# A change to a kernel

A Trainium2 kernel in Tile for eight cores. Each change is traced through the code before it is run; then its result is given, and at the end why.

## The reference

~~~python
import math
import jax, jax.numpy as jnp
from jax import lax
import numpy as np
D_MODEL = 1024
BATCH = 1
SEQ = 2048
DEPTH = 1
EXPAND = 2
D_INNER = EXPAND * D_MODEL
D_SB = D_INNER // 2
D_SSD = D_INNER - D_SB
SB_HEAD_DIM = 64
SB_HEADS = D_SB // SB_HEAD_DIM
SB_BLOCK = 128
SSD_HEAD_DIM = 64
SSD_HEADS = D_SSD // SSD_HEAD_DIM
SSD_GROUPS = 2
SSD_STATE = 128
SSD_CHUNK = 128
CONV_W = 4
CONV_DIM = D_SSD + 2 * SSD_GROUPS * SSD_STATE
D_IN_PROJ = 4 * D_SB + D_SSD + CONV_DIM + SSD_HEADS
EPS = 1e-6
kernel_name = "hymba_stickbreaking_ssd_layer"
def rmsnorm(x, w):
    xf = x.astype(jnp.float32)
    y = xf * lax.rsqrt(jnp.mean(xf * xf, axis=-1, keepdims=True) + EPS)
    return (y * w.astype(jnp.float32)).astype(x.dtype)
def causal_depthwise_conv(u, w, b):
    l = u.shape[1]
    up = jnp.pad(u, ((0, 0), (CONV_W - 1, 0), (0, 0)))
    out = b
    for i in range(CONV_W):
        out = out + up[:, i:i + l] * w[i]
    return out
def stick_breaking_attention(q, k, v):
    b, l, h, d = q.shape
    nb = l // SB_BLOCK
    scale = 1.0 / math.sqrt(d)
    qb = q.astype(jnp.float32).reshape(b, nb, SB_BLOCK, h, d).transpose(1, 0, 2, 3, 4)
    kf = k.astype(jnp.float32)
    vf = v.astype(jnp.float32)
    key_pos = jnp.arange(l)
    def block(args):
        qi, i = args
        z = jnp.einsum('bqhd,bkhd->bhqk', qi, kf) * scale
        q_pos = i * SB_BLOCK + jnp.arange(SB_BLOCK)
        mask = key_pos[None, :] < q_pos[:, None]
        log_keep = jnp.where(mask, jax.nn.log_sigmoid(-z), 0.0)
        rest = lax.cumsum(log_keep, axis=3, reverse=True) - log_keep
        w = jnp.where(mask, jnp.exp(jax.nn.log_sigmoid(z) + rest), 0.0)
        return jnp.einsum('bhqk,bkhd->bqhd', w, vf)
    o = lax.map(block, (qb, jnp.arange(nb)))
    return o.transpose(1, 0, 2, 3, 4).reshape(b, l, h, d)
def ssd_chunked(xh, dt, a, Bm, Cm):
    b, l, h, p = xh.shape
    g, n = Bm.shape[2], Bm.shape[3]
    hpg = h // g
    c = l // SSD_CHUNK
    Q = SSD_CHUNK
    x = (xh.astype(jnp.float32) * dt[..., None]).reshape(b, c, Q, g, hpg, p)
    dA = (dt * a).reshape(b, c, Q, g, hpg).transpose(0, 1, 3, 4, 2)
    Bc = Bm.astype(jnp.float32).reshape(b, c, Q, g, n)
    Cc = Cm.astype(jnp.float32).reshape(b, c, Q, g, n)
    a_cs = jnp.cumsum(dA, axis=-1)
    seg = a_cs[..., :, None] - a_cs[..., None, :]
    tri = jnp.tril(jnp.ones((Q, Q), dtype=bool))
    Lmat = jnp.exp(jnp.where(tri, seg, -jnp.inf))
    cb = jnp.einsum('bctgn,bcsgn->bcgts', Cc, Bc)
    wts = cb[:, :, :, None] * Lmat
    y_diag = jnp.einsum('bcgkts,bcsgkp->bctgkp', wts, x)
    decay_to_end = jnp.exp(a_cs[..., -1:] - a_cs)
    states = jnp.einsum('bcsgn,bcgks,bcsgkp->bcgkpn', Bc, decay_to_end, x)
    chunk_decay = jnp.exp(a_cs[..., -1])
    def step(carry, inp):
        st, dec = inp
        return carry * dec[..., None, None] + st, carry
    init = jnp.zeros((b, g, hpg, p, n), jnp.float32)
    _, states_in = lax.scan(step, init, (jnp.moveaxis(states, 1, 0), jnp.moveaxis(chunk_decay, 1, 0)))
    states_in = jnp.moveaxis(states_in, 0, 1)
    y_off = jnp.einsum('bctgn,bcgkpn,bcgkt->bctgkp', Cc, states_in, jnp.exp(a_cs))
    return (y_diag + y_off).reshape(b, l, h, p)
def hybrid_layer(x, norm_w, w_in, q_norm_w, k_norm_w, conv_w, conv_b, dt_bias,
                 A_log, D_skip, sb_norm_w, ssd_norm_w, w_out):
    b, l, _ = x.shape
    hn = rmsnorm(x, norm_w)
    proj = hn @ w_in
    i1 = D_SB; i2 = 2 * D_SB; i3 = 3 * D_SB; i4 = 4 * D_SB
    i5 = i4 + D_SSD; i6 = i5 + CONV_DIM
    q, k, v, z_sb, z_ssd, xBC, dt_raw = jnp.split(proj, [i1, i2, i3, i4, i5, i6], axis=-1)
    q = rmsnorm(q.reshape(b, l, SB_HEADS, SB_HEAD_DIM), q_norm_w)
    k = rmsnorm(k.reshape(b, l, SB_HEADS, SB_HEAD_DIM), k_norm_w)
    v = v.reshape(b, l, SB_HEADS, SB_HEAD_DIM)
    o_sb = stick_breaking_attention(q, k, v).reshape(b, l, D_SB).astype(x.dtype)
    y_sb = rmsnorm(o_sb * jax.nn.silu(z_sb), sb_norm_w)
    xBC = jax.nn.silu(causal_depthwise_conv(xBC, conv_w, conv_b))
    xs, Bm, Cm = jnp.split(xBC, [D_SSD, D_SSD + SSD_GROUPS * SSD_STATE], axis=-1)
    xs = xs.reshape(b, l, SSD_HEADS, SSD_HEAD_DIM)
    dt = jax.nn.softplus(dt_raw.astype(jnp.float32) + dt_bias.astype(jnp.float32))
    a = -jnp.exp(A_log.astype(jnp.float32))
    y = ssd_chunked(xs, dt, a,
                    Bm.reshape(b, l, SSD_GROUPS, SSD_STATE),
                    Cm.reshape(b, l, SSD_GROUPS, SSD_STATE))
    y = y + D_skip.astype(jnp.float32)[:, None] * xs.astype(jnp.float32)
    y = y.reshape(b, l, D_SSD).astype(x.dtype)
    y_ssd = rmsnorm(y * jax.nn.silu(z_ssd), ssd_norm_w)
    mixed = jnp.concatenate([y_sb, y_ssd], axis=-1)
    return x + mixed @ w_out
def setup_float32(seed: int = 0) -> dict:
    key = jax.random.key(0)
    ks = jax.random.split(key, 14)
    f32 = jnp.float32
    x = jax.random.normal(ks[0], (BATCH, SEQ, D_MODEL), f32)
    norm_w = 1.0 + 0.02 * jax.random.normal(ks[1], (DEPTH, D_MODEL), f32)
    w_in = jax.random.normal(ks[2], (DEPTH, D_MODEL, D_IN_PROJ), f32) * D_MODEL ** -0.5
    q_norm_w = 1.0 + 0.02 * jax.random.normal(ks[3], (DEPTH, SB_HEAD_DIM), f32)
    k_norm_w = 1.0 + 0.02 * jax.random.normal(ks[4], (DEPTH, SB_HEAD_DIM), f32)
    conv_w = jax.random.normal(ks[5], (DEPTH, CONV_W, CONV_DIM), f32) * CONV_W ** -0.5
    conv_b = 0.01 * jax.random.normal(ks[6], (DEPTH, CONV_DIM), f32)
    u = jax.random.uniform(ks[7], (DEPTH, SSD_HEADS), f32)
    dt0 = jnp.exp(u * (math.log(0.1) - math.log(0.001)) + math.log(0.001))
    dt_bias = dt0 + jnp.log(-jnp.expm1(-dt0))
    A_log = jnp.log(jax.random.uniform(ks[8], (DEPTH, SSD_HEADS), f32, minval=1.0, maxval=16.0))
    D_skip = 1.0 + 0.02 * jax.random.normal(ks[9], (DEPTH, SSD_HEADS), f32)
    sb_norm_w = 1.0 + 0.02 * jax.random.normal(ks[10], (DEPTH, D_SB), f32)
    ssd_norm_w = 1.0 + 0.02 * jax.random.normal(ks[11], (DEPTH, D_SSD), f32)
    w_out = jax.random.normal(ks[12], (DEPTH, D_INNER, D_MODEL), f32) * D_INNER ** -0.5
    return {"x": x, "norm_w": norm_w, "w_in": w_in, "q_norm_w": q_norm_w,
            "k_norm_w": k_norm_w, "conv_w": conv_w, "conv_b": conv_b,
            "dt_bias": dt_bias, "A_log": A_log, "D_skip": D_skip,
            "sb_norm_w": sb_norm_w, "ssd_norm_w": ssd_norm_w, "w_out": w_out}
def reference_float32(x, norm_w, w_in, q_norm_w, k_norm_w, conv_w, conv_b, dt_bias,
              A_log, D_skip, sb_norm_w, ssd_norm_w, w_out):
    for layer in range(DEPTH):
        x = hybrid_layer(x, norm_w[layer], w_in[layer], q_norm_w[layer], k_norm_w[layer],
                         conv_w[layer], conv_b[layer], dt_bias[layer], A_log[layer],
                         D_skip[layer], sb_norm_w[layer], ssd_norm_w[layer], w_out[layer])
    return x
_drawn_inputs = setup_float32
def setup_float32(seed=0):
    import zlib
    import numpy as np
    out = dict(_drawn_inputs(seed))
    spreads = {}
    factors = {'q_norm_w': 8.0,
     'k_norm_w': 8.0,
     'conv_b': 7.279,
     'D_skip': 7.032,
     'sb_norm_w': 5.843,
     'ssd_norm_w': 5.686}
    for name, (base, spread) in spreads.items():
        noise = np.random.default_rng([zlib.crc32(name.encode()), seed]).standard_normal(out[name].shape)
        drawn = base * np.exp(spread * noise) if base else spread * noise
        out[name] = __import__('jax').numpy.asarray(drawn.astype(out[name].dtype))
    for name, factor in factors.items():
        out[name] = (out[name] * factor).astype(out[name].dtype)
    return out
def setup_inputs():
    return {k: jnp.asarray(v).astype(jnp.bfloat16) for k, v in setup_float32(0).items()}
def reference(**inputs):
    out = reference_float32(**{k: v.astype(jnp.float32) for k, v in inputs.items()})
    return jax.tree.map(lambda v: v.astype(jnp.bfloat16), out)
~~~

## The kernel

This version passes the check below. Parts that the changes do not touch are left out, as marked.

~~~python
from concourse import bass, mybir
F32 = mybir.dt.float32
BF = mybir.dt.bfloat16
AF = mybir.ActivationFunctionType
ALU = mybir.AluOpType
AX = mybir.AxisListType
EPS = 1e-6
NEG = -29952.0
def input_shard_spec():
    return {}
def hi16(ap):
    names = " ".join("abcd"[i] for i in range(len(ap.shape) - 2))
    v = ap.bitcast(BF)
    return v.rearrange(f"p {names} (f two) -> p {names} f two", two=2)[..., 1]
def kernel(tc, ins, outs):
# ... lines 16 to 26 left out
    with es, nc.allow_non_contiguous_dma(reason="small parameter loads"):
        cst = es.enter_context(tc.tile_pool(name="cst", bufs=1))
        per = es.enter_context(tc.tile_pool(name="per", bufs=1))
        ps = es.enter_context(tc.tile_pool(name="ps", bufs=1, space=PS))
        early = ExitStack()
        spp = early.enter_context(tc.tile_pool(name="spp", bufs=1))
        def mmt(name, dt=F32, tag="mm", bufs=2):
            return ps.tile([128, 512 if dt == F32 else 1024], dt, name=name, tag=tag, bufs=bufs)
        st = per.tile([128, 2, 2, 1024], BF, name="st", tag="st", bufs=1)
        xo = st[:, 0]
        nc.sync.dma_start(out=xo[:, 0, :], in_=x[0, bass.ds(pid * 128, 128), :])
        nc.scalar.dma_start(out=xo[:, 1, :], in_=x[0, bass.ds(pid_act * 128 + 1024, 128), :])
        xr = per.tile([128, 2, 1024], BF, name="xr")
        ident = cst.tile([128, 128], BF, name="ident")
        nc.gpsimd.memset(ident[:], 0.0)
        nc.gpsimd.affine_select(out=ident[:], in_=ident[:], compare_op=ALU.not_equal, fill=1.0, base=0, pattern=[[-1, 128]], channel_multiplier=1)
        mhalf = cst.tile([128, 8], F32, name="mhalf")
        nc.vector.memset(mhalf[:], -0.5)
        nw = cst.tile([128, 8], BF, name="nw")
        nc.sync.dma_start(out=nw[:], in_=ins["norm_w"][0, :].rearrange("(k p) -> p k", p=128))
        W1 = per.tile([128, 8, 386], BF, name="W1", tag="W1", bufs=1)
        W2 = per.tile([128, 8, 256], BF, name="W2", tag="W2", bufs=1)
        W3 = per.tile([128, 8, 384], BF, name="W3", tag="W3", bufs=1)
        grp = pid // 4
        def wload(dst, off):
            n = dst.shape[2]
            return nc.sync.dma_start(out=dst, in_=w_in[0, :, bass.ds(off, n)].rearrange("(k p) c -> p k c", p=128))
        for s in range(3):
            wload(W1[:, :, s * 128:(s + 1) * 128], pid * 128 + s * 1024)
        wload(W1[:, :, 384:386], pid * 2 + 6656)
        qkw = cst.tile([128, 2], BF, name="qkw")
        hp = cst.tile([128, 3, 2], BF, name="hp")
        cw = cst.tile([128, 3, 5], BF, name="cw")
        onw = cst.tile([128, 16], BF, name="onw")
        def rsq(dst, src, scale, n):
            nc.gpsimd.tensor_scalar(out=dst, in0=src, scalar1=scale, scalar2=EPS, op0=ALU.mult, op1=ALU.add)
            nc.gpsimd.tensor_tensor(out=dst, in0=dst, in1=mhalf[:, 0:n], op=ALU.pow)
        def late_loads(behind):
            ld = []
            for h in range(2):
                ld.append(nc.sync.dma_start(out=qkw[h * 64:h * 64 + 64, 0:1], in_=ins["q_norm_w"][0, :].rearrange("(p o) -> p o", o=1)))
                ld.append(nc.sync.dma_start(out=qkw[h * 64:h * 64 + 64, 1:2], in_=ins["k_norm_w"][0, :].rearrange("(p o) -> p o", o=1)))
            for i, nm in enumerate(("dt_bias", "A_log", "D_skip")):
                ld.append(nc.sync.dma_start(out=hp[:, i, :], in_=ins[nm][0:1, bass.ds(pid * 2, 2)].to_broadcast([128, 2])))
            ld.append(wload(W3[:, :, 0:128], pid * 128 + 5120))
            ld.append(wload(W3[:, :, 128:256], grp * 128 + 6144))
            ld.append(wload(W3[:, :, 256:384], grp * 128 + 6400))
            for i, off in enumerate((pid * 128, grp * 128 + 1024, grp * 128 + 1280)):
                ld.append(nc.sync.dma_start(out=cw[:, i, 0:4], in_=ins["conv_w"][0, :, bass.ds(off, 128)].rearrange("w p -> p w")))
                ld.append(nc.sync.dma_start(out=cw[:, i, 4:5], in_=ins["conv_b"][0, bass.ds(off, 128)].rearrange("(p o) -> p o", o=1)))
            for s in range(2):
                ld.append(wload(W2[:, :, s * 128:(s + 1) * 128], pid * 128 + (3 + s) * 1024))
            for Q in range(4):
                ld.append(nc.sync.dma_start(out=xr[64 * (Q % 2):64 * (Q % 2) + 64, Q // 2, :], in_=x[0, bass.ds(pid * 64 + Q * 512, 64), :]))
            ld.append(nc.sync.dma_start(out=onw[:, 0:8], in_=ins["sb_norm_w"][0, :].rearrange("(k p) -> p k", p=128)))
            ld.append(nc.sync.dma_start(out=onw[:, 8:16], in_=ins["ssd_norm_w"][0, :].rearrange("(k p) -> p k", p=128)))
            for i in ld:
                tc.add_manual_dep(i.ins, behind.ins.name, mybir.DependencyInfo(mybir.DependencyClass.Sync, mybir.DependencyReason.DATA), reason="behind the all-gather")
        hT = [per.tile([128, 8, 8, 128], BF, name=f"hT{p}", tag="big", bufs=2) for p in range(2)]
        hown = [st[:, 1, p, :].rearrange("p (k t) -> p k t", k=8) for p in range(2)]
        for p in range(2):
            ssx = cst.tile([128, 1], F32, name=f"ssx{p}")
            hn = spp.tile([128, 1024], BF, name="hn", tag="hn", bufs=2)
            nc.scalar.activation(hn[:], xo[:, p, :], AF.Square, accum_out=ssx[:])
            rx = cst.tile([128, 1], F32, name=f"rx{p}")
            rsq(rx[:], ssx[:], 1.0 / 1024, 1)
            nc.vector.tensor_scalar(out=hn[:], in0=xo[:, p, :], scalar1=rx[:], scalar2=None, op0=ALU.mult)
            tpp = mmt("tpx", BF)
            for k in range(8):
                nc.tensor.transpose(tpp[:, k * 128:(k + 1) * 128], hn[:, k * 128:(k + 1) * 128], ident[:])
            hw = nc.vector.tensor_tensor(out=hown[p], in0=tpp[:].rearrange("p (k t) -> p k t", k=8),
                                         in1=nw[:].unsqueeze(2).to_broadcast([128, 8, 128]), op=ALU.mult)
            with tc.collective(replica_groups=groups, shared_outs=[hT[p][:]], sems=1) as cc:
                (rs,) = cc.sems
                inc = cc.remote_dma_broadcast_einops(hT[p][:].rearrange("p r k t -> p r (k t)"), st[:, 1, p, :], remote_sem=rs, repeat="R p f -> S p R f")
                cc.wait_inc(rs, inc, acquire=[hT[p][:]])
        def h_tile(T, k):
            return hT[T // 8][:, T % 8, k, :]
        late_loads(hw)
        ones = cst.tile([128, 128], BF, name="ones")
        nc.vector.memset(ones[:], 1.0)
        nones = cst.tile([128, 128], BF, name="nones")
        nc.vector.memset(nones[:], -1.0)
        ntri = cst.tile([128, 128], BF, name="ntri")
        nc.gpsimd.affine_select(out=ntri[:], in_=nones[:], compare_op=ALU.is_gt, fill=0.0, base=0, pattern=[[-1, 128]], channel_multiplier=1)
        zero = cst.tile([128, 128], BF, name="zero")
        nc.vector.memset(zero[:], 0.0)
        sbmask = cst.tile([128, 128], BF, name="sbmask")
        nc.gpsimd.affine_select(out=sbmask[:], in_=zero[:], compare_op=ALU.is_gt, fill=NEG, base=0, pattern=[[1, 128]], channel_multiplier=-1)
        sdmask = cst.tile([128, 128], BF, name="sdmask")
        nc.gpsimd.affine_select(out=sdmask[:], in_=zero[:], compare_op=ALU.is_ge, fill=NEG, base=0, pattern=[[1, 128]], channel_multiplier=-1)
        onesf = cst.tile([128, 128], F32, name="onesf")
        nc.vector.memset(onesf[:], 1.0)
        triuf = cst.tile([128, 128], F32, name="triuf")
        nc.gpsimd.affine_select(out=triuf[:], in_=onesf[:], compare_op=ALU.is_ge, fill=0.0, base=0, pattern=[[1, 128]], channel_multiplier=-1)
        triu = cst.tile([128, 128], BF, name="triu")
        nc.vector.tensor_copy(triu[:], triuf[:])
        qz = [per.tile([128, 2048], BF, name=f"qz{h}") for h in range(2)]
        for h in range(2):
            nc.vector.memset(qz[h][64 - 64 * h:128 - 64 * h, :], 0.0)
        kT = per.tile([128, 2048], BF, name="kT")
        v = per.tile([128, 16, 128], BF, name="v")
        dtr = per.tile([128, 16, 2], F32, name="dtr")
        wqk = cst.tile([128, 1], F32, name="wqk")
        nc.vector.tensor_scalar(out=wqk[:], in0=qkw[:, 0:1], scalar1=qkw[:, 1:2], scalar2=0.125, op0=ALU.mult, op1=ALU.mult)
        def proj_qkv(T):
# ... lines 133 to 149 stand in the diff
            nc.tensor.transpose(tq[:, 128:256], qf[:, 128:256], ident[:])
            sl = slice(T * 128, T * 128 + 128)
            for h in range(2):
# ... lines 153 to 158 stand in the diff
            for J in range(Q + 1):
                for h in range(2):
                    if J == Q:
                        Et[Q, J, h] = per.tile([128, 1280], BF, name=f"E{Q}{J}{h}")[:]
                    elif Q == 3:
                        Et[Q, J, h] = e3[:, 2 * J + h, :]
                    else:
                        Et[Q, J, h] = per.tile([128, 2048], BF, name=f"E{Q}{J}{h}")[:]
        DOFF = [0, 512, 896, 1152]
        def evw(Q, J, h, b):
            if J == Q:
# ... lines 170 to 270 stand in the diff
            r = nc.scalar.activation(*a, **kw)
            after(r, last_sp[0])
            return r
        def gates(Q):
            z4 = zh[:, 4 * Q:4 * Q + 4, :]
            th = lat.tile([128, 4, 256], BF, name="th", tag="th", bufs=2)
            actx(th[:], z4, AF.Tanh)
            nc.vector.scalar_tensor_tensor(out=z4, in0=th[:], scalar=1.0, in1=z4, op0=ALU.add, op1=ALU.mult)
        grecv = [[lat.tile([128, 8, 2, 64], BF, name=f"gr{i}{p}") for p in range(2)] for i in range(2)]
        def exchange(i, Q, gsend):
            dst = grecv[i][Q // 2][:, :, Q % 2, :]
            with tc.collective(replica_groups=groups, shared_outs=[dst], sems=1) as cc:
                (rs,) = cc.sems
                inc = cc.remote_dma_broadcast_einops(dst, gsend[:], remote_sem=rs, rearrange="R p S f -> S p R f")
                cc.wait_inc(rs, inc, acquire=[dst])
        def send4(i, g, Q):
            tp = mmt("tg", BF, tag="tp", bufs=1)
            for a in range(4):
                nc.tensor.transpose(tp[:, a * 128:(a + 1) * 128], g[:, a, :], ident[:])
            gsend = lat.tile([128, 8, 64], BF, name="gs", tag="gs", bufs=3)
            nc.vector.tensor_copy(gsend[:].rearrange("p a b -> p (a b)"), tp[:, 0:512])
            exchange(i, Q, gsend)
        def attn_B(Q):
            acc = lat.tile([128, 4, 2, 64], F32, name="oacc", tag="oacc", bufs=2)
            if Q > 0:
                Gq = cst.tile([128, 6, 2, 4], F32, name=f"G{Q}")
                actx(Gq[:, 0:2 * Q].rearrange("p a b c -> p (a b c)"), G[Q][:, 0:2 * Q, :].rearrange("p a b -> p (a b)"), AF.Exp, scale=-1.0)
            for J in range(Q, -1, -1):
                for h in range(2):
                    E = Et[Q, J, h]
                    actx(E, E, AF.Exp)
                for half in ([(0, 1, 2, 3)] if J == Q else [(2, 3), (0, 1)]):
                    o = mmt("o", tag="z0", bufs=2)
                    ov = o[:].rearrange("p (i h d) -> p i h d", i=4, h=2)
                    for i in range(4):
                        for h in range(2):
                            bs = [b for b in half if J < Q or b <= i]
                            for n, b in enumerate(bs):
                                e, off = evw(Q, J, h, b)
                                nc.tensor.matmul(ov[:, i, h, :], lhsT=e[:, i * 128 - off:i * 128 - off + 128], rhs=v[:, 4 * J + b, 64 * h:64 * h + 64],
                                                 start=(n == 0), stop=(n == len(bs) - 1))
                    if J == Q:
                        nc.vector.tensor_copy(acc[:], ov)
                    else:
                        tmp = lat.tile([128, 4, 2, 64], F32, name="otmp", tag="otmp", bufs=2)
                        gb = Gq[:, 2 * J + half[0] // 2, :, :].rearrange("p h i -> p i h").unsqueeze(3).to_broadcast([128, 4, 2, 64])
                        nc.vector.tensor_tensor(out=tmp[:], in0=ov, in1=gb, op=ALU.mult)
                        nc.gpsimd.tensor_tensor(out=acc[:], in0=acc[:], in1=tmp[:], op=ALU.add)
            g = lat.tile([128, 4, 128], BF, name="gsb", tag="g", bufs=2)
            nc.vector.tensor_tensor(out=g[:], in0=acc[:].rearrange("p i h d -> p i (h d)"), in1=zh[:, 4 * Q:4 * Q + 4, 0:128], op=ALU.mult)
            send4(0, g, Q)
        ab = cst.tile([128, 2], F32, name="ab")
        dtb = dts[:].rearrange("p (a b) -> p a b", b=2)
        dA = lat.tile([128, 16, 2], F32, name="dA")
        dAh = lat.tile([128, 32], BF, name="dAh")
        dAl = lat.tile([128, 32], BF, name="dAl")
        acs = lat.tile([128, 32], F32, name="acs")
        ea = lat.tile([128, 16, 2], F32, name="ea")
        de = lat.tile([128, 16, 2], F32, name="de")
        dec = lat.tile([128, 16, 2], F32, name="dec")
        diagD = cst.tile([128, 128], BF, name="diagD")
        state = lat.tile([128, 128], F32, name="state")
        fl = lambda t: t[:].rearrange("p a b -> p (a b)")
        def ssd_setup():
            actx(ab[:], hp[:, 1, :], AF.Exp)
            nab = cst.tile([128, 2], F32, name="nab")
            nc.vector.tensor_scalar(out=nab[:], in0=ab[:], scalar1=-1.0, scalar2=None, op0=ALU.mult)
            nc.vector.tensor_tensor(out=dA[:], in0=dtb, in1=nab[:].unsqueeze(1).to_broadcast([128, 16, 2]), op=ALU.mult)
            nc.vector.tensor_copy(dAh[:], fl(dA))
            nc.vector.tensor_tensor(out=dAl[:], in0=fl(dA), in1=dAh[:], op=ALU.subtract)
            a1 = mmt("a1", tag="cs", bufs=1)
            nc.tensor.matmul(a1[:, 0:32], lhsT=triuf[:], rhs=fl(dA), start=True, stop=True)
            a2 = mmt("a2")
            nc.tensor.matmul(a2[:, 0:32], lhsT=onesf[:], rhs=fl(dA), start=True, stop=True)
            nc.vector.tensor_copy(acs[:], a1[:, 0:32])
            dd = lat.tile([128, 32], F32, name="dd")
            nc.vector.tensor_tensor(out=dd[:], in0=a2[:, 0:32], in1=acs[:], op=ALU.subtract)
            actx(fl(de), dd[:], AF.Exp)
            actx(fl(ea), acs[:], AF.Exp)
            actx(fl(dec), a2[:, 0:32], AF.Exp)
            for h in range(2):
                hsl = slice(64 * h, 64 * h + 64)
                nc.vector.tensor_scalar(out=diagD[:, hsl], in0=ident[:, hsl], scalar1=hp[:, 2, h:h + 1], scalar2=None, op0=ALU.mult)
            nc.vector.memset(state[:], 0.0)
        def ssd4(c0):
            yd = mmt("yd", tag="z1", bufs=2)
            yo = mmt("yo", tag="z1", bufs=2)
            for c2 in (c0, c0 + 2):
                ar = mmt("ar")
                for a in range(4):
                    ch = c2 * 2 + a
                    sl = ar[:, a * 128:(a + 1) * 128]
                    nc.tensor.matmul(sl, lhsT=dAh[:, ch:ch + 1].to_broadcast([128, 128]), rhs=triu[:], start=True, stop=False)
                    nc.tensor.matmul(sl, lhsT=dAl[:, ch:ch + 1].to_broadcast([128, 128]), rhs=triu[:], start=False, stop=False)
                    nc.tensor.matmul(sl, lhsT=ident[:], rhs=sdmask[:], start=False, stop=True)
                seg = lat.tile([128, 4, 128], F32, name="seg", tag="seg", bufs=1)
                nc.vector.tensor_tensor(out=seg[:], in0=ar[:].rearrange("p (a t) -> p a t", a=4), in1=acs[:, c2 * 2:c2 * 2 + 4].unsqueeze(2).to_broadcast([128, 4, 128]), op=ALU.subtract)
                L = lat.tile([128, 2, 2, 128], BF, name="L", tag="L", bufs=2)
                actx(L[:].rearrange("p c h t -> p (c h t)"), seg[:].rearrange("p a t -> p (a t)"), AF.Exp)
                cb = mmt("cb")
                for a in range(2):
                    cs = slice((c2 + a) * 128, (c2 + a) * 128 + 128)
                    nc.tensor.matmul(cb[:, a * 128:a * 128 + 128], lhsT=xbc[1][:, cs], rhs=xbc[2][:, cs], start=True, stop=True)
                wt = lat.tile([128, 2, 2, 128], BF, name="wt", tag="wt", bufs=2)
                nc.vector.tensor_tensor(out=wt[:], in0=cb[:, 0:256].rearrange("p (c t) -> p c t", c=2).unsqueeze(2).to_broadcast([128, 2, 2, 128]), in1=L[:], op=ALU.mult)
                for a in range(2):
                    c = c2 + a
                    ci = c - c0
                    cs = slice(c * 128, c * 128 + 128)
                    tp = mmt("tx", BF, tag="tp", bufs=1)
                    nc.tensor.transpose(tp[:, 0:128], xbc[0][:, cs], ident[:])
                    nc.tensor.transpose(tp[:, 128:256], xbc[1][:, cs], ident[:])
                    xdt = lat.tile([128, 2, 64], BF, name="xdt", tag="xdt", bufs=2)
                    nc.vector.tensor_tensor(out=xdt[:], in0=tp[:, 0:128].rearrange("p (h d) -> p h d", h=2), in1=dtb[:, c, :].unsqueeze(2).to_broadcast([128, 2, 64]), op=ALU.mult)
                    bt = lat.tile([128, 128], BF, name="bt", tag="bt", bufs=2)
                    nc.scalar.copy(bt[:], tp[:, 128:256])
                    xde = lat.tile([128, 2, 64], BF, name="xde", tag="xde", bufs=2)
                    nc.gpsimd.tensor_tensor(out=xde[:], in0=xdt[:], in1=de[:, c, :].unsqueeze(2).to_broadcast([128, 2, 64]), op=ALU.mult)
                    y = yd[:, ci * 128:ci * 128 + 128]
                    nc.tensor.matmul(y, lhsT=xbc[0][:, cs], rhs=diagD[:], start=True, stop=True)
                    for h in range(2):
                        nc.tensor.matmul(y[:, 64 * h:64 * h + 64], lhsT=wt[:, a, h, :], rhs=xdt[:, h, :], start=False, stop=True, skip_group_check=True)
                    stb = lat.tile([128, 128], BF, name="stb", tag="stb", bufs=2)
                    nc.scalar.copy(stb[:], state[:])
                    nc.tensor.matmul(yo[:, ci * 128:ci * 128 + 128], lhsT=xbc[2][:, cs], rhs=stb[:], start=True, stop=True)
                    if c < 15:
                        st = mmt("st")
                        nc.tensor.matmul(st[:, 0:128], lhsT=bt[:], rhs=xde[:].rearrange("p h d -> p (h d)"), start=True, stop=True)
                        for h in range(2):
                            hsl = slice(64 * h, 64 * h + 64)
                            nc.vector.scalar_tensor_tensor(out=state[:, hsl], in0=state[:, hsl], scalar=dec[:, c, h:h + 1], in1=st[:, hsl], op0=ALU.mult, op1=ALU.add)
            y1 = lat.tile([128, 8, 64], F32, name="y1", tag="f2", bufs=1)
            nc.vector.tensor_tensor(out=y1[:], in0=yo[:].rearrange("p (a d) -> p a d", d=64), in1=ea[:, c0:c0 + 4, :].rearrange("p a b -> p (a b)").unsqueeze(2).to_broadcast([128, 8, 64]), op=ALU.mult)
            y1f = y1[:].rearrange("p a d -> p (a d)")
            nc.vector.tensor_tensor(out=y1f, in0=yd[:], in1=y1f, op=ALU.add)
            g = lat.tile([128, 4, 128], BF, name="gssd", tag="g", bufs=2)
            nc.vector.tensor_tensor(out=g[:], in0=y1[:].rearrange("p (a h) d -> p a (h d)", h=2), in1=zh[:, c0:c0 + 4, 128:256], op=ALU.mult)
            send4(1, g, c0 // 4)
        wo = [None, None]
        def load_wo():
            for i in range(2):
                wo[i] = per.tile([128, 8, 1024], BF, name=f"wo{i}", tag="big", bufs=2)
# ... lines 413 to 415 left out
            for m in range(16):
                w = wo[m // 8][:, m % 8, :]
                nc.vector.tensor_scalar(out=w, in0=w, scalar1=onw[:, m:m + 1], scalar2=None, op0=ALU.mult)
        def rnorm(i, p):
            sq = lat.tile([128, 8, 2, 64], BF, name="sqg", tag="sqg", bufs=1)
            nc.vector.tensor_tensor(out=sq[:], in0=grecv[i][p][:], in1=grecv[i][p][:], op=ALU.mult)
            sp = mmt("ssg", tag="cs", bufs=1)
            for s in range(8):
                nc.tensor.matmul(sp[:, 0:1], lhsT=sq[:, s, :, :], rhs=ones[:, 0:1], start=(s == 0), stop=(s == 7))
            ss = cst.tile([128, 1], F32, name=f"ss{i}{p}")
            nc.vector.tensor_copy(ss[:], sp[:, 0:1])
            r = cst.tile([128, 1], F32, name=f"r{i}{p}")
            rsq(r[:], ss[:], 1.0 / 1024, 1)
            return r
        def rnorm_q(Q):
            p, q = divmod(Q, 2)
            hs = slice(64 * q, 64 * q + 64)
            sq = lat.tile([128, 8, 64], BF, name="sqq", tag="sqg", bufs=1)
            nc.vector.tensor_tensor(out=sq[:], in0=grecv[0][p][:, :, q, :], in1=grecv[0][p][:, :, q, :], op=ALU.mult)
            sp = mmt("ssg", tag="cs", bufs=1)
            for s in range(8):
                nc.tensor.matmul(sp[hs, 0:1], lhsT=sq[:, s, :], rhs=ones[:, 0:1], start=(s == 0), stop=(s == 7))
            r = cst.tile([128, 1], F32, name=f"rq{Q}")
            nc.vector.tensor_copy(r[hs, :], sp[hs, 0:1])
            nc.gpsimd.tensor_scalar(out=r[hs, :], in0=r[hs, :], scalar1=1.0 / 1024, scalar2=EPS, op0=ALU.mult, op1=ALU.add)
            nc.gpsimd.tensor_tensor(out=r[hs, :], in0=r[hs, :], in1=mhalf[hs, 0:1], op=ALU.pow)
            return r
        def share(ob, Q0, nq, ns):
            q0 = Q0 % 2
            ofull = per.tile([128, 8, 1024], BF, name="ofull", tag="e3", bufs=1) if Q0 not in shared else shared[Q0]
# ... lines 446 to 448 left out
            with tc.collective(replica_groups=groups, shared_outs=[dst], sems=1) as cc:
                (rs,) = cc.sems
                inc = cc.remote_dma_broadcast_einops(dst, ob[P, ns], remote_sem=rs, repeat="R p f -> S p R f")
# ... lines 452 to 458 left out
        def half_ssd(p):
            r = rnorm(1, p)
            t = per.tile([128, 1024], F32, name=f"ot{p}", tag=f"W{3 - p}", bufs=1)
            for ns in NS:
                op = mmt("op", tag="z1", bufs=2)
                for s in range(8):
                    nc.tensor.matmul(op[:], lhsT=grecv[1][p][:, s, :, :], rhs=wo[1][:, s, ns], start=(s == 0), stop=(s == 7))
                nc.vector.scalar_tensor_tensor(out=t[:, ns], in0=op[:], scalar=r[:], in1=xr[:, p, ns], op0=ALU.mult, op1=ALU.add)
            return t
        def half_sb(p, t):
            r = rnorm(0, p)
            ob = obs[:, p, :]
            for ns in NS:
                op = mmt("op", tag="z1", bufs=2)
                for s in range(8):
                    nc.tensor.matmul(op[:], lhsT=grecv[0][p][:, s, :, :], rhs=wo[0][:, s, ns], start=(s == 0), stop=(s == 7))
                nc.vector.scalar_tensor_tensor(out=ob[:, ns], in0=op[:], scalar=r[:], in1=t[:, ns], op0=ALU.mult, op1=ALU.add)
            share(ob, 2 * p, 2, slice(0, 1024))
        def half_sb_q(Q, t, ob):
# ... lines 478 to 480 left out
            for ns in NS:
                op = mmt("op", tag="z1", bufs=2)
                for s in range(8):
                    nc.tensor.matmul(op[hs, :], lhsT=grecv[0][p][:, s, q, :], rhs=wo[0][:, s, ns], start=(s == 0), stop=(s == 7))
                nc.vector.scalar_tensor_tensor(out=ob[hs, ns], in0=op[hs, :], scalar=r[hs, :], in1=t[hs, ns], op0=ALU.mult, op1=ALU.add)
                share(ob, Q, 1, ns)
        for i in range(3):
            last_silu = actx(xbc[i][:], xbc[i][:], AF.Silu)
        last_sp[0] = last_silu
# ... lines 490 to 503 left out
        obs = per.tile([128, 2, 1024], BF, name="obs", tag="W1", bufs=1)
# ... lines 505 to 509 left out
~~~

## The check

Each version is built for the chip and then run in the instruction-level simulator with its race detector on. The run must end, and the outputs must be finite and agree with the reference within bounds. A version can fail by a data race, a semaphore race, a deadlock, NaN or inf, wrong values, a read of memory that it has not written, or a refusal by the build. The simulator fills memory that was never written with NaN and refuses most reads of bytes that still belong to an earlier tile. Tile gives a tile its slot at its first write; tiles of one tag take their slots in the order in which the code first writes them, while other ready work may be reordered; a deadlock over slots is found when the kernel is built. The race detector takes semaphore waits and drains, with what follows from them, as order. Queue order serves between TensorE's matmuls and transposes, except in the row-tile case below; on another engine it does not order a compute instruction's write after an earlier compute instruction's read, whatever the distance. It also counts as data races, when nothing orders them, two engines on one PSUM bank and 32-partition quadrant, reads included; two matmuls from different row tiles of one tiling mode into one bank and quadrant; and two Pool instructions in which different Q7 cores both read or both write the same 16 partitions, the cores being counted from each operand's start partition. A wait on an engine's compute instruction covers its earlier compute instructions. Most reads of SBUF or PSUM bytes last written under another tensor's name are refused, padding included.

## Change 1, to the kernel above

~~~diff
--- before.py
+++ after.py
@@ -133,17 +133,21 @@
             acc = mmt("pqkv")
             for k in range(8):
                 nc.tensor.matmul(acc[:, 0:386], lhsT=h_tile(T, k), rhs=W1[:, k, :], start=(k == 0), stop=(k == 7))
+            raw = spp.tile([128, 4, 64], F32, name="raw", tag="raw", bufs=3)
+            rf = raw[:].rearrange("p a b -> p (a b)")
+            nc.scalar.copy(rf, acc[:, 0:256])
+            nc.scalar.copy(v[:, T, :], acc[:, 256:384])
+            nc.vector.tensor_tensor(out=dtr[:, T, :], in0=acc[:, 384:386], in1=hp[:, 0, :], op=ALU.add)
             sq = spp.tile([128, 4, 64], F32, name="sq", tag="sq", bufs=2)
-            nc.scalar.activation(sq[:].rearrange("p a b -> p (a b)"), acc[:, 0:256], AF.Square)
+            nc.scalar.activation(sq[:].rearrange("p a b -> p (a b)"), rf, AF.Square)
             ss = cst.tile([128, 4], F32, name="ssq", tag="ssq", bufs=4)
             nc.vector.tensor_reduce(ss[:], sq[:], axis=AX.X, op=ALU.add)
             rq = cst.tile([128, 4], F32, name="rq", tag="rq", bufs=4)
             rsq(rq[:], ss[:], 1.0 / 64, 4)
-            qn = spp.tile([128, 4, 64], BF, name="qn", tag="qn", bufs=2)
-            nc.vector.tensor_tensor(out=qn[:], in0=acc[:, 0:256].rearrange("p (a b) -> p a b", a=4),
-                                    in1=rq[:].unsqueeze(2).to_broadcast([128, 4, 64]), op=ALU.mult)
-            nc.scalar.copy(v[:, T, :], acc[:, 256:384])
-            nc.vector.tensor_tensor(out=dtr[:, T, :], in0=acc[:, 384:386], in1=hp[:, 0, :], op=ALU.add)
+            qn = spp.tile([128, 4, 64], BF, name="qn", tag="qn", bufs=3)
+            nc.vector.tensor_tensor(out=qn[:], in0=raw[:], in1=rq[:].unsqueeze(2).to_broadcast([128, 4, 64]), op=ALU.mult)
+            return qn
+        def turn_qk(T, qn):
             tq = mmt("tq", BF, tag="tp", bufs=1)
             qf = qn[:].rearrange("p a b -> p (a b)")
             nc.tensor.transpose(tq[:, 0:128], qf[:, 0:128], ident[:])
@@ -153,6 +157,37 @@
                 hs = slice(64 * h, 64 * h + 64)
                 nc.vector.tensor_scalar(out=qz[h][hs, sl], in0=tq[hs, 0:128], scalar1=wqk[hs, :], scalar2=None, op0=ALU.mult)
             nc.scalar.copy(kT[:, sl], tq[:, 128:256])
+        xbc = [per.tile([128, 2048], BF, name=f"xbc{i}") for i in range(3)]
+        cwf = cst.tile([128, 3, 5], F32, name="cwf")
+        nc.vector.tensor_copy(cwf[:], cw[:])
+        dgs = {}
+        U = {}
+        def proj_xbc(i, q4):
+            if q4 == 0:
+                dgs[i] = spp.tile([128, 4, 128], BF, name="dg", tag="dg", bufs=2)
+                for t in range(4):
+                    nc.vector.tensor_scalar(out=dgs[i][:, t, :], in0=ident[:], scalar1=cwf[:, i, t:t + 1], scalar2=None, op0=ALU.mult)
+            acc = mmt("pc")
+            for k in range(8):
+                nc.tensor.matmul(acc[:], lhsT=W3[:, k, i * 128:(i + 1) * 128], rhs=hT[q4 // 2][:, 4 * (q4 % 2):4 * (q4 % 2) + 4, k, :], start=(k == 0), stop=(k == 7))
+            u = spp.tile([128, 516], BF, name="U", tag="U", bufs=3)
+            if q4 == 0:
+                nc.vector.memset(u[:, 0:3], 0.0)
+            else:
+                nc.vector.tensor_copy(u[:, 0:3], U[i, q4 - 1][:, 512:515])
+            nc.scalar.copy(u[:, 3:515], acc[:])
+            U[i, q4] = u
+        def conv(i, q4):
+            cv = mmt("cv")
+            for t in range(4):
+                nc.tensor.matmul(cv[:], lhsT=dgs[i][:, t, :], rhs=U[i, q4][:, t:t + 512], start=(t == 0), stop=(t == 3))
+            nc.scalar.activation(xbc[i][:, 512 * q4:512 * q4 + 512], cv[:], AF.Identity, bias=cwf[:, i, 4:5])
+        zh = per.tile([128, 16, 256], BF, name="zh", tag="st", bufs=1)
+        def proj_z(T):
+            acc = mmt("pz")
+            for k in range(8):
+                nc.tensor.matmul(acc[:, 0:256], lhsT=h_tile(T, k), rhs=W2[:, k, :], start=(k == 0), stop=(k == 7))
+            nc.vector.tensor_scalar(out=zh[:, T, :], in0=acc[:, 0:256], scalar1=0.5, scalar2=None, op0=ALU.mult)
         Et = {}
         e3 = per.tile([128, 6, 2048], BF, name="e3", tag="e3", bufs=1)
         for Q in range(4):
@@ -170,101 +205,137 @@
                 return Et[Q, J, h][:, DOFF[b]:DOFF[b] + 512 - 128 * b], 128 * b
             return Et[Q, J, h][:, 512 * b:512 * b + 512], 0
         last_sp = [None]
-        def block(Q, j, h, off, S):
-            n = 512 - off
-            z = mmt("z", tag=f"z{h}", bufs=2)
-            nc.tensor.matmul(z[:, 0:n], lhsT=kT[:, j * 128:(j + 1) * 128], rhs=qz[h][:, Q * 512 + off:Q * 512 + 512], start=True, stop=True)
-            if j >= 4 * Q:
-                nc.tensor.matmul(z[:, 0:128], lhsT=ident[:], rhs=sbmask[:], start=False, stop=True, skip_group_check=True)
-            last_sp[0] = nc.scalar.activation(S, z[:, 0:n], AF.Softplus)
-            return z
-        def tri(z, S, n):
-            nc.tensor.matmul(z[:, 0:n], lhsT=ntri[:], rhs=hi16(S), start=False, stop=True, skip_group_check=True)
-        def later(z, Y):
-            nc.tensor.matmul(z, lhsT=nones[:], rhs=hi16(Y), start=False, stop=True, skip_group_check=True)
-        def attn_diag(Q, h):
-            S = spp.tile([128, 1280], F32, name="S", tag="S", bufs=5)
-            Y = None
-            for b in (3, 2, 1, 0):
-                n = 512 - 128 * b
-                Sb = S[:, DOFF[b]:DOFF[b] + n]
-                z = block(Q, 4 * Q + b, h, 128 * b, Sb)
-                tri(z, Sb, n)
-                if b < 3:
-                    later(z[:, 128:n], Y)
-                nc.vector.tensor_tensor(out=evw(Q, Q, h, b)[0], in0=z[:, 0:n], in1=Sb, op=ALU.subtract)
-                if b == 3:
-                    Y = Sb
-                elif b > 0 or Q > 0:
-                    Y2 = spp.tile([128, 512], F32, name="Y", tag="Y", bufs=4)
-                    nc.gpsimd.tensor_copy(Y2[:, 0:128], Sb[:, 0:128])
-                    nc.gpsimd.tensor_tensor(out=Y2[:, 128:n], in0=Y, in1=Sb[:, 128:n], op=ALU.add)
-                    Y = Y2[:, 0:n]
-            return Y
-        def attn_pair(Q, J, h):
-            S = spp.tile([128, 1280], F32, name="S", tag="S", bufs=5)
-            Sb = [S[:, 512 * b:512 * b + 512] for b in range(2)]
-            z1 = block(Q, 2 * J + 1, h, 0, Sb[1])
-            z0 = block(Q, 2 * J, h, 0, Sb[0])
-            tri(z1, Sb[1], 512)
-            nc.vector.tensor_tensor(out=evw(Q, J // 2, h, 2 * (J % 2) + 1)[0], in0=z1[:], in1=Sb[1], op=ALU.subtract)
-            tri(z0, Sb[0], 512)
-            later(z0[:], Sb[1])
-            nc.vector.tensor_tensor(out=evw(Q, J // 2, h, 2 * (J % 2))[0], in0=z0[:], in1=Sb[0], op=ALU.subtract)
-            if J == 0:
-                return None
-            Y2 = spp.tile([128, 512], F32, name="Y", tag="Y", bufs=4)
-            nc.gpsimd.tensor_tensor(out=Y2[:], in0=Sb[0], in1=Sb[1], op=ALU.add)
-            return Y2[:]
         G = {}
-        def attn_A(Q):
-            if Q > 0:
+        Yd = {}
+        class Step:
+            def __init__(self, u, Q, j1, h):
+                self.u, self.Q, self.j1, self.h = u, Q, j1, h
+                self.diag = j1 >= 4 * Q
+                self.offs = [max(0, 128 * (j - 4 * Q)) for j in (j1, j1 - 1)]
+            def first(self):
+                S = spp.tile([128, 1024], F32, name="S", tag="S", bufs=5)
+                self.z, self.S = [], []
+                at = 0
+                Q, h = self.Q, self.h
+                for a in range(2):
+                    j, off = self.j1 - a, self.offs[a]
+                    n = 512 - off
+                    z = mmt("z", tag=f"z{self.u % 2}", bufs=2)
+                    nc.tensor.matmul(z[:, 0:n], lhsT=kT[:, j * 128:(j + 1) * 128], rhs=qz[h][:, Q * 512 + off:Q * 512 + 512], start=True, stop=True)
+                    if self.diag:
+                        nc.tensor.matmul(z[:, 0:128], lhsT=ident[:], rhs=sbmask[:], start=False, stop=True, skip_group_check=True)
+                    last_sp[0] = nc.scalar.activation(S[:, at:at + n], z[:, 0:n], AF.Softplus)
+                    self.z.append(z)
+                    self.S.append(S[:, at:at + n])
+                    at += n
+                self.out = None
+                self.Y = [None, self.S[0]]
+                if self.diag:
+                    last = self.j1 % 4 == 1
+                    if last:
+                        self.Y[0] = Yd[Q, h]
+                        self.Y[1] = self.grow(Yd[Q, h], self.S[0])
+                    if not last or Q > 0:
+                        self.out = Yd[Q, h] = self.grow(self.Y[1], self.S[1])
+                elif self.j1 > 1:
+                    Y = spp.tile([128, 512], F32, name="Y", tag="Y", bufs=5)
+                    nc.gpsimd.tensor_tensor(out=Y[:], in0=self.S[0], in1=self.S[1], op=ALU.add)
+                    self.out = Y[:]
+            def grow(self, Y, S):
+                n = S.shape[1]
+                Y2 = spp.tile([128, 512], F32, name="Y", tag="Y", bufs=5)
+                nc.gpsimd.tensor_copy(Y2[:, 0:128], S[:, 0:128])
+                nc.gpsimd.tensor_tensor(out=Y2[:, 128:n], in0=Y, in1=S[:, 128:n], op=ALU.add)
+                return Y2[:, 0:n]
+            def second(self):
+                for a in range(2):
+                    z, S, Y = self.z[a], self.S[a], self.Y[a]
+                    n = S.shape[1]
+                    nc.tensor.matmul(z[:, 0:n], lhsT=ntri[:], rhs=hi16(S), start=False, stop=True, skip_group_check=True)
+                    if Y is not None:
+                        nc.tensor.matmul(z[:, n - Y.shape[1]:n], lhsT=nones[:], rhs=hi16(Y), start=False, stop=True, skip_group_check=True)
+                    j = self.j1 - a
+                    nc.vector.tensor_tensor(out=evw(self.Q, j // 4, self.h, j % 4)[0], in0=z[:, 0:n], in1=S, op=ALU.subtract)
+        def carry(Q, J, Ys):
+            cs = mmt("cs", tag="cs", bufs=1)
+            for h in range(2):
+                for i in range(4):
+                    nc.tensor.matmul(cs[:, h * 4 + i:h * 4 + i + 1], lhsT=hi16(Ys[h][:, i * 128:(i + 1) * 128]), rhs=ones[:, 0:1], start=True, stop=True)
+            if J == 2 * Q:
                 G[Q] = cst.tile([128, 6, 8], F32, name=f"R{Q}")
-            for J in range(2 * Q, -1, -1):
-                Ys = [attn_diag(Q, h) if J == 2 * Q else attn_pair(Q, J, h) for h in range(2)]
-                if J > 0:
-                    cs = mmt("cs", tag="cs", bufs=1)
+                nc.vector.tensor_copy(G[Q][:, J - 1, :], cs[:, 0:8])
+            else:
+                nc.vector.tensor_tensor(out=G[Q][:, J - 1, :], in0=cs[:, 0:8], in1=G[Q][:, J, :], op=ALU.add)
+        dts = per.tile([128, 32], F32, name="dts")
+        waiting = []
+        def qkv_piece(T):
+            waiting.append((T, proj_qkv(T)))
+            if len(waiting) > 2:
+                turn_qk(*waiting.pop(0))
+        conv_wait = []
+        def xbc_piece(i, q4):
+            proj_xbc(i, q4)
+            conv_wait.append((i, q4))
+        fill = [(1.7, lambda T=T: qkv_piece(T), T) for T in range(4, 8)]
+        xb = [(i, q4) for i in range(3) for q4 in range(4)]
+        def add_xbc(n):
+            for _ in range(n):
+                i, q4 = xb.pop(0)
+                fill.append((2.1, lambda i=i, q4=q4: xbc_piece(i, q4), None))
+                if conv_lag:
+                    ci = conv_lag.pop(0)
+                    fill.append((1.05, lambda ci=ci: conv(*ci), None))
+                conv_lag.append((i, q4))
+        conv_lag = []
+        for T in range(8, 16):
+            fill.append((1.7, lambda T=T: qkv_piece(T), T))
+            add_xbc(1)
+        add_xbc(4)
+        fill.append((1.05, lambda: conv(*conv_lag[0]), None))
+        for T in range(16):
+            fill.append((1.06, lambda T=T: proj_z(T), None))
+        def need_tiles(T1):
+            while any(f[2] is not None and f[2] <= T1 for f in fill):
+                fill.pop(0)[1]()
+            while waiting and waiting[0][0] <= T1:
+                turn_qk(*waiting.pop(0))
+        NSTEP = 1.9
+        with tc.manual_schedule(engines={mybir.EngineType.PE}):
+            for T in range(4):
+                qkv_piece(T)
+            steps = []
+            u = 0
+            for Q in range(4):
+                for j1 in range(4 * Q + 3, 0, -2):
                     for h in range(2):
-                        for i in range(4):
-                            nc.tensor.matmul(cs[:, h * 4 + i:h * 4 + i + 1], lhsT=hi16(Ys[h][:, i * 128:(i + 1) * 128]), rhs=ones[:, 0:1], start=True, stop=True)
-                    if J == 2 * Q:
-                        nc.vector.tensor_copy(G[Q][:, J - 1, :], cs[:, 0:8])
-                    else:
-                        nc.vector.tensor_tensor(out=G[Q][:, J - 1, :], in0=cs[:, 0:8], in1=G[Q][:, J, :], op=ALU.add)
-        for Q in range(4):
-            for T in range(4 * Q, 4 * Q + 4):
-                proj_qkv(T)
-            attn_A(Q)
-        dts = per.tile([128, 32], F32, name="dts")
-        last_sp[0] = nc.scalar.activation(dts[:], dtr[:].rearrange("p a b -> p (a b)"), AF.Softplus)
-        xbc = [per.tile([128, 2048], BF, name=f"xbc{i}") for i in range(3)]
-        cwf = cst.tile([128, 3, 5], F32, name="cwf")
-        nc.vector.tensor_copy(cwf[:], cw[:])
-        def proj_conv(i):
-            U = per.tile([128, 2051], BF, name="U", tag="W1", bufs=1)
-            nc.gpsimd.memset(U[:, 0:3], 0.0)
-            dg = spp.tile([128, 4, 128], BF, name="dg", tag="dg", bufs=2)
-            for t in range(4):
-                nc.vector.tensor_scalar(out=dg[:, t, :], in0=ident[:], scalar1=cwf[:, i, t:t + 1], scalar2=None, op0=ALU.mult)
-            for q4 in range(4):
-                acc = mmt("pc")
-                for k in range(8):
-                    nc.tensor.matmul(acc[:], lhsT=W3[:, k, i * 128:(i + 1) * 128], rhs=hT[q4 // 2][:, 4 * (q4 % 2):4 * (q4 % 2) + 4, k, :], start=(k == 0), stop=(k == 7))
-                nc.scalar.copy(U[:, 3 + 512 * q4:3 + 512 * q4 + 512], acc[:])
-                cv = mmt("cv")
-                for t in range(4):
-                    nc.tensor.matmul(cv[:], lhsT=dg[:, t, :], rhs=U[:, 512 * q4 + t:512 * q4 + t + 512], start=(t == 0), stop=(t == 3))
-                nc.scalar.activation(xbc[i][:, 512 * q4:512 * q4 + 512], cv[:], AF.Identity, bias=cwf[:, i, 4:5])
-        for i in range(3):
-            proj_conv(i)
-        zh = per.tile([128, 16, 256], BF, name="zh", tag="st", bufs=1)
-        def proj_z(T):
-            acc = mmt("pz")
-            for k in range(8):
-                nc.tensor.matmul(acc[:, 0:256], lhsT=h_tile(T, k), rhs=W2[:, k, :], start=(k == 0), stop=(k == 7))
-            nc.vector.tensor_scalar(out=zh[:, T, :], in0=acc[:, 0:256], scalar1=0.5, scalar2=None, op0=ALU.mult)
-        for T in range(16):
-            proj_z(T)
+                        steps.append(Step(u, Q, j1, h))
+                        u += 1
+            need_tiles(3)
+            steps[0].first()
+            credit = 0.0
+            pend = []
+            for u, st_ in enumerate(steps):
+                credit += NSTEP
+                while fill and credit > 0:
+                    c, f, _ = fill.pop(0)
+                    f()
+                    credit -= c
+                if u + 1 < len(steps):
+                    nx = steps[u + 1]
+                    if nx.Q != st_.Q:
+                        need_tiles(4 * nx.Q + 3)
+                        if nx.Q == 3:
+                            last_sp[0] = nc.scalar.activation(dts[:], dtr[:].rearrange("p a b -> p (a b)"), AF.Softplus)
+                    nx.first()
+                st_.second()
+                for c in pend:
+                    carry(*c)
+                pend = []
+                Q, J = st_.Q, st_.j1 // 2
+                if st_.h == 1 and 0 < J <= 2 * Q:
+                    pend.append((Q, J, [steps[u - 1].out, st_.out]))
+            for c, f, _ in fill:
+                f()
         early.close()
         lat = es.enter_context(tc.tile_pool(name="lat", bufs=1, reuse_waits="tile"))
         def actx(*a, **kw):
~~~

### Trace

1. The diff by hunk.
- `proj_qkv`: new SBUF tile `raw` (spp, 3 bufs); `qn` goes to 3 bufs. The function returns `qn`, and `turn_qk` becomes a separate function holding the `tq` part (PSUM tag `tp`).
- `proj_xbc`/`conv`/`proj_z` move earlier. `U` leaves per tag `W1` for spp, `[128,516]` with 3 bufs. `dgs`, `xbc`, `cwf` and `zh` (tag `st`) are declared before the attention.
- `attn_diag`/`attn_pair` become `Step.first`/`second`: tags `z0`/`z1` go by step parity, `S` shrinks to 1024 columns (5 bufs), `Y` goes to 5 bufs.
- `carry`, the `fill` list, `need_tiles`, and PE in code order under `manual_schedule`.

2. `raw`. ACT writes all of `rf` from `acc[:, 0:256]`. ACT `Square` and DVE `qn` read it later, and Tile adds the semaphores. ACT and DVE both read the `acc` bank (`v`, `dtr`). The Trainium skill, PSUM page, makes two reading engines on one bank and quadrant a collision. Both accesses are on one tile, and Tile serializes same-bank pairs of engines. `dtr` still gets columns 384:386. Nothing is read unwritten.

3. `qn` slots. T0 and T1 are appended. T2 makes three, so T0 is turned. T3 takes T0's slot after its transposes, and T1 is turned. At each new `proj_qkv` only two are waiting, so three slots suffice. `need_tiles(3)` turns T2 and T3 before `steps[0].first()`. At a change of Q, `need_tiles(4 * nx.Q + 3)` precedes `nx.first()`, so `kT` and `qz` up to tile 4Q+3 are written first. At Q=3 all sixteen `dtr` rows precede the `dts` softplus. Closed by those calls.

4. The fill order. With T=8 comes xbc(0,0); with T=9, xbc(0,1) then conv(0,0); each further xbc is followed by the previous conv. Eight calls plus `add_xbc(4)` use all twelve of `xb`. `conv_lag` then holds only (2,3), so the late lambda `conv(*conv_lag[0])` is right. The rest of `fill` is drained after the steps, so every `xbc` and `zh` byte is written. `conv_wait` is never read.

5. `U` indexing. `u[:, 3:515]` holds 512 positions and `u[:, 0:3]` is zero or `U[i, q4 - 1][:, 512:515]`, positions 509..511 of the piece before. `conv` reads t..t+511, at most column 514. Column 515 is neither written nor read. Slots: xbc(i,q4) is made before conv(i,q4-1), so two are live of three. `dg`: dgs[1] is made at xbc(1,0) while conv(0,3) is pending, two of two. dgs[2] comes after conv(0,3). No cycle.

6. `Step.first` shapes. Q=0, j1=3: offsets 384 and 256, n = 128 and 256, S columns 0:128 and 128:384. j1=1: offsets 128 and 0, n = 384 and 512, 896 columns. Off-diagonal: 512+512 = 1024, exactly the tile. In j1=3, `Y[1]` is `S[0]` (128 wide) into z[:, 128:256]. `grow` gives 256 columns. In j1=1, `Y[0]` is 256 wide into z[:, 128:384], and `grow(Yd, S[0])` is 384 wide into z[:, 128:512]. `out` is 512 wide. These are the suffix sums of the old `attn_diag`. The in0/in1 widths 128, 256 and 384 match.

7. Carries. Q=1: j1=7 has J=3 > 2, skipped. j1=5, J=2 creates `G[1]` and fills row 1. j1=3, J=1 fills row 0 from row 1. j1=1, J=0 is skipped. Q=3: J=6 fills row 5, down to row 0, within six rows. `first` makes an `out` for every J used (`not last or Q > 0`, `self.j1 > 1`). Each carry runs one step late, while both `out` tiles are still held.

8. PSUM. Tags mm 2, tp 1, z0 2, z1 2, cs 1: eight banks. Iteration u emits first(u+1), second(u). first(u+1) takes z{(u+1)%2}, whose two slots were held by step u-1, and second(u-1) is earlier on PE; its DVE evictions depend on nothing later. `start=True` clears bits only in a z tile's own bank, and the later `start=False` matmuls write inside the columns already set, so they accumulate. The softplus read in between is on the same tile and gets a semaphore. Fill work uses only mm and tp; mm readers on ACT and DVE need no later PE work.

9. `Y` slots: do five deadlock? For Q>0 call the steps u0..u3. u0 makes a, u1 makes b, u2 makes c and d, u3 makes e and f. f is the sixth, and first(u3) is coded before second(u2), which still reads a as `Y[0]`. So f's Pool write waits for a PE matmul coded later. That matmul needs z(u2), S(u2) and a, all made earlier. PE reaches it after the z matmuls of first(u3), which do not read f. Pool work coded behind f (`rsq` of later fill) feeds only PE work after second(u2). f is late but no cycle forms.

10. Continuing: g of u4 sees b, d, e, f, g, five exactly; b goes at second(u3). h of u5 follows that, with d, f, g, h live. Off-diagonal, Y(u) is held to the carry after second(u+2), while first(u+3) adds a fourth: four of five. At a Q boundary, j1=1 off-diagonal makes none and the earlier carry is done. `S`: two or three of five are live.

11. Moved tiles. `cwf` reads `cw`, loaded by DMAs waiting on `hw`, a DVE instruction emitted before it; no loop. `zh` takes the slot of `st` after the broadcasts read it. `hT` is read by the fill and replaced by `wo` only afterwards. `last_sp[0]` is still a softplus of the last step when `actx` first uses it in the code. The DVE memset or copy of `u[:, 0:3]` and the ACT write from column 3 touch different bytes.

12. Space in spp, bytes per partition: hn 4096, sq 2048, raw 3072, qn 1536, S 20480, Y 10240, dg 2048, U 3×1056 = 3168; 46688, up 3680. per: st 8192, xr 4096, W1 6176, W2 4096, W3 6144, big 32768, qz 8192, kT 4096, v 4096, dtr 128, xbc 12288, e3 24576, diagonal E 20480, other E 24576, dts 128; 160032. cst with 32-byte padding is about 5472. The total is 212192 against about 208 KiB (the Trainium skill, SBUF page: 224 less 16 of scratch). It fits by about 600 bytes. Left-out lines could add a small tile, which cannot be settled.

13. Operands. The new Pool instructions touch only SBUF (`grow`, the pair sum). `raw`, `U` and `dg` have engine-legal dtypes, and matmul operands are bf16, including `hi16` views of the fp32 `Y` slices. No race is found, as every new access goes through a Tile tile.

14. Weighing. The riskiest access is the sixth `Y`, closed by second(u2) needing only a and c. The next is the narrow SBUF total, which fits as counted. The index maps reproduce the old sums. The forecast is that the version passes, with the space margin as the main doubt.

Verdict before the run: it passes the check (chance of passing: 80 in 100).

### Result

The version passed the check.

## Why change 1 passed

A near version gave wrong values:

~~~text
AssertionError: relative error 3.104097e-02 > 2e-2
assert 0.031040965215073203 < 0.02
~~~

From that version to this one:

~~~diff
--- before.py
+++ after.py
@@ -229,4 +229,5 @@
                     self.S.append(S[:, at:at + n])
                     at += n
+                self.out = None
                 self.Y = [None, self.S[0]]
                 if self.diag:
@@ -236,9 +237,9 @@
                         self.Y[1] = self.grow(Yd[Q, h], self.S[0])
                     if not last or Q > 0:
-                        Yd[Q, h] = self.grow(self.Y[1], self.S[1])
+                        self.out = Yd[Q, h] = self.grow(self.Y[1], self.S[1])
                 elif self.j1 > 1:
                     Y = spp.tile([128, 512], F32, name="Y", tag="Y", bufs=5)
                     nc.gpsimd.tensor_tensor(out=Y[:], in0=self.S[0], in1=self.S[1], op=ALU.add)
-                    Yd[Q, h] = Y[:]
+                    self.out = Y[:]
             def grow(self, Y, S):
                 n = S.shape[1]
@@ -333,5 +334,5 @@
                 Q, J = st_.Q, st_.j1 // 2
                 if st_.h == 1 and 0 < J <= 2 * Q:
-                    pend.append((Q, J, [Yd[Q, 0], Yd[Q, 1]]))
+                    pend.append((Q, J, [steps[u - 1].out, st_.out]))
             for c, f, _ in fill:
                 f()
~~~

The fragile place is the hand-over from `first` to `carry`. Iteration u emits `nx.first()` before `st_.second()`, and only then runs `pend.append`. After an `h == 1` step, `nx` is head 0 of the next lower pair, so its `first` has already made that pair's sum.

In the near version both results lived in `Yd[Q, h]`, and the append read `Yd[Q, 0], Yd[Q, 1]`. Head 1 was still its own. Head 0 was already the next pair's, except at J=1, since the `j1 = 1` step off the diagonal makes no sum. For Q=3, J=6 to 2 used the sums of pairs 5 to 1 for head 0, and J=1 added pair 1 again: row 0 of `G[3]` lost the diagonal total and counted pair 1 twice. `attn_B` scales with `AF.Exp, scale=-1.0` of these rows, so head 0 got finite wrong weights, which fits 3.1e-2 against 2e-2.

`[steps[u - 1].out, st_.out]` binds the sums to their own steps, so the look-ahead cannot replace them. The deciding rule is the code's own: a Python dictionary entry is read when `append` runs. Tile ordered the tile that was named, so no race could be reported.

The kernel before the change had no look-ahead: `Ys` was built and used within one J.

On a chip. No chip run of this version is shown, and a pass in the simulator leaves that open.

The trace in hindsight. The forecast was right. Step 7 decided the carry, but only by lifetime ("while both `out` tiles are still held"); it never asked whether `first` of the next step could replace what the append reads, the fault the near version had.

Step 6 is false in one place: following Q=0, j1=1 it says "`out` is 512 wide". There `if not last or Q > 0` fails and no `out` is grown; 512 holds for Q above 0. The sums of step 12 recount to 46688, 160032 and 212192.

The pass settles the space margin, which rested partly on left-out lines, and the sixth `Y` of step 9: the build found no cycle.

To carry over. When a loop is software-pipelined so that the next step's first half is emitted before the current step's results are collected, check that every shared Python name read afterwards still denotes the current step's tile.
